# A change to a kernel

A Trainium2 kernel in raw Bass. Each change is traced through the code before it is run; then its result is given, and at the end why.

## The inputs

From the reference program:

~~~python
D_MODEL = 1024
BATCH = 1
SEQ = 1024
DEPTH = 1
N_MIXERS = 2
N_ATTN_LAYERS = (DEPTH + N_MIXERS - 1) // N_MIXERS
N_SSM_LAYERS = DEPTH // N_MIXERS
ATTN_HEAD_DIM = 64
ATTN_HEADS = D_MODEL // ATTN_HEAD_DIM
Q_BLOCK = 128
SSM_EXPAND = 2
SSM_D_INNER = SSM_EXPAND * D_MODEL
SSM_HEAD_DIM = 64
SSM_HEADS = SSM_D_INNER // SSM_HEAD_DIM
SSM_GROUPS = 8
SSM_STATE = 128
SSM_CONV = 4
SSM_CHUNK = 128
SSM_XBC = SSM_D_INNER + 2 * SSM_GROUPS * SSM_STATE
FFN_DIM = 2816
FFN_CONV = 3
PLE_DIM = 256
LN_EPS = 1e-5
RMS_EPS = 1e-5
DEEPNORM_ALPHA = (2 * DEPTH) ** 0.25
DEEPNORM_BETA = (8 * DEPTH) ** -0.25
RET_HEADS = 4
RET_HEAD_DIM = D_MODEL // 2 // RET_HEADS
RET_WIDTH = RET_HEADS * RET_HEAD_DIM
RET_CHUNK = 128
DN_HEADS = 4
DN_HEAD_DIM = D_MODEL // 2 // DN_HEADS
DN_WIDTH = DN_HEADS * DN_HEAD_DIM
DN_CHUNK = 64
CONV_WIDTH = 4
ROPE_THETA = 10000.0
N_GROUPS = 4
EXPERTS_PER_GROUP = 8
N_EXPERTS = N_GROUPS * EXPERTS_PER_GROUP
TOP_K = 2
D_EXPERT = D_MODEL // 2
N_MOD = 6
def setup_inputs(seed=0):
    out = dict(first_inputs(seed))
    for name, value in second_inputs(seed + 1).items():
        if name != "x":
            out[name + "_2"] = value
    return out
def setup_inputs(seed=0):
    import zlib
    import numpy as np
    out = dict(_drawn_inputs(seed))
    spreads = {}
    factors = {'ffn_conv_b': 3.982,
     'ple_b_gate': 8.0,
     'norm1_w_2': 3.395,
     'dn_norm_w_2': 6.807,
     'norm2_w_2': 2.821,
     'b_group_2': 8.701,
     'b_expert_2': 8.0,
     'final_norm_w_2': 26.423}
    for name, (base, spread) in spreads.items():
        noise = np.random.default_rng([zlib.crc32(name.encode()), seed]).standard_normal(out[name].shape)
        drawn = base * np.exp(spread * noise) if base else spread * noise
        out[name] = __import__('jax').numpy.asarray(drawn.astype(out[name].dtype))
    for name, factor in factors.items():
        out[name] = (out[name] * factor).astype(out[name].dtype)
    return out
~~~

## The kernel

This version passes the check below. Parts that the changes do not touch are left out, as marked.

~~~python
import itertools
from contextlib import ExitStack
import numpy as np
import concourse.bass as bass
from concourse import mybir
F32 = mybir.dt.float32
F32R = mybir.dt.float32r
BF16 = mybir.dt.bfloat16
I32 = mybir.dt.int32
U32 = mybir.dt.uint32
ALU = mybir.AluOpType
ACT = mybir.ActivationFunctionType
AX_X = mybir.AxisListType.X
ds = bass.ds
P = 128
T = 1024
D = 1024
TT = T // P
DT = D // P
# ... lines 20 to 29 left out
EPS = 1e-6
MH = 4
MHD = 128
MW = MH * MHD
QKV = 3 * MW // P
N_MOD = 6
GROUPS = 4
PER_GROUP = 8
EXPERTS = GROUPS * PER_GROUP
# ... lines 39 to 67 left out
THIN = 32
TILES = P // THIN
FCHUNK = T // TILES
ROUTE_THIN = 64
# ... lines 72 to 80 left out
SCALE = HD ** -0.5
# ... lines 82 to 88 left out
def stage_attention(nc, d, m):
    with ExitStack() as ctx:
        def sb(name, shape, dt=F32):
            return ctx.enter_context(nc.sbuf_tensor(name, shape, dt))
        def sem(name):
            return nc.alloc_semaphore(name)
# ... lines 95 to 107 left out
        inv = sb("inv", [P, 4])
# ... lines 109 to 127 left out
        scored, maxed, exped, inverted, normed = (sem(n) for n in (
# ... lines 129 to 132 left out
        ps = m.ps
# ... lines 134 to 423 left out
        def _(act):
            def qk_copy(p, j, h, bank):
                return act.activation(qk[:, p % 2, j, h * HALF:(h + 1) * HALF], ps[:, bank, :], ACT.Copy,
                                      scale=(SCALE if j == 0 else 1.0))
# ... lines 428 to 504 left out
def turn_tile(pe, ps, bank, rows, ident):
    for k in range(DT):
        ins = pe.transpose(ps[:, bank + k // 4, (k % 4) * P:(k % 4 + 1) * P], rows[:, k * P:(k + 1) * P],
                           ident)
    return ins
def two_banks(ps, bank):
    return ps[:, bank:bank + 2, :].rearrange("p b (k n) -> p (b k) n", n=P)
class Norm:
    def __init__(self, sb, sem, name):
        self.stats = sb(name + "_stats", [P, TT, 2, 6])
        self.mean = sb(name + "_mean", [P, TT, 2])
        self.std = sb(name + "_std", [P, TT, 2])
# ... lines 517 to 519 left out
        self.var_done, self.rooted = sem(name + "_var_done"), sem(name + "_rooted")
        self.inverted, self.normed = sem(name + "_inverted"), sem(name + "_normed")
        self.scaled, self.shifted = sem(name + "_scaled"), sem(name + "_shifted")
# ... lines 523 to 547 left out
    def normalise(self, dve, row, t):
        dve.wait_ge(self.rooted, t + 1)
        dve.reciprocal(self.std[:, t, 1:2], self.std[:, t, 0:1]).then_inc(self.inverted, 1)
        dve.scalar_tensor_tensor(row, row, self.mean[:, t, 0:1], self.g[:], ALU.subtract, ALU.mult
                                 ).then_inc(self.scaled, 1)
        dve.wait_ge(self.inverted, t + 1)
        dve.wait_ge(self.scaled, t + 1)
        dve.scalar_tensor_tensor(row, row, self.std[:, t, 1:2], self.b[:], ALU.mult, ALU.add
                                 ).then_inc(self.shifted, 1)
# ... lines 557 to 562 left out
def stage_attention_out(nc, d, m):
    with ExitStack() as ctx:
        def sb(name, shape, dt=F32):
            return ctx.enter_context(nc.sbuf_tensor(name, shape, dt))
        def sem(name):
            return nc.alloc_semaphore(name)
# ... lines 569 to 574 left out
        spilled = sem("ao_x1_spilled")
        ps = m.ps
# ... lines 577 to 652 left out
def stage_ffn_up(nc, d, m):
    with ExitStack() as ctx:
        def sb(name, shape, dt=F32):
            return ctx.enter_context(nc.sbuf_tensor(name, shape, dt))
        def sem(name):
            return nc.alloc_semaphore(name)
        TAPS = 3
# ... lines 660 to 668 left out
        ps = m.ps
# ... lines 670 to 707 left out
        def _(act):
            act.wait_ge(taps_loaded, 32)
            with act.Fori(0, FT // 2) as i:
                for s in range(2):
# ... lines 712 to 714 left out
                    act.activation(conv[:, s, :], g_of(s), ACT.Identity, bias=bias[:, ds(c, 1)],
                                   scale=taps[:, ds(c, 1), TAPS - 1]).then_inc(tap2, 1)
# ... lines 717 to 735 left out
class PerLayerInput:
# ... lines 737 to 743 left out
        self.d, self.m, self.ps = d, m, m.ps
        self.w, self.wp, self.pT, self.bg, self.z, self.c, self.wa, self.nw, self.square = m.ple_tiles
        self.loaded = [sem(f"ple_loaded{n}") for n in range(NH)]
        self.p_loaded, self.rows_loaded, self.c_loaded = sem("ple_p_loaded"), sem("ple_rows_loaded"), sem("c_loaded")
        self.a_loaded = [sem(f"ada_loaded{n}") for n in range(N_MOD)]
        self.ada = [sem(f"ada_step{n}") for n in range(N_MOD)]
        self.summed, self.biased, self.gated, self.scaled, self.added = (
            sem("ple_" + n) for n in ("summed", "biased", "gated", "scaled", "added"))
# ... lines 752 to 754 left out
        self.squared = sem("norm1_squared")
# ... lines 756 to 817 left out
    def on_scalar(self, act, turn_out):
# ... lines 819 to 824 left out
        def square_tile(t):
# ... lines 826 to 828 left out
            act.activation(self.square[:], self.m.res[:, t, :], ACT.Square, accum_out=self.m.norm1_ss[:, t:t + 1]
                           ).then_inc(self.squared, 1)
# ... lines 831 to 844 left out
    def on_vector(self, dve):
        dve.wait_ge(self.rows_loaded, 16)
# ... lines 847 to 857 left out
        def norm_scale(j):
            scale = self.m.mod[:, (3 * j + 1) * D:(3 * j + 2) * D]
# ... lines 860 to 862 left out
        for i in range(NH * TT):
# ... lines 864 to 878 left out
            dve.tensor_tensor(self.z[:, i % 2], self.z[:, i % 2], self.ps[:, b + 1, :], ALU.mult).then_inc(self.scaled, 1)
            dve.wait_ge(self.scaled, i + 1)
            dve.tensor_tensor(self.m.res[:, t, cols], self.m.res[:, t, cols], self.z[:, i % 2], ALU.add
                              ).then_inc(self.added, 1)
def stage_ffn_down_and_input(nc, d, m):
    with ExitStack() as ctx:
        def sb(name, shape, dt=F32):
            return ctx.enter_context(nc.sbuf_tensor(name, shape, dt))
        def sem(name):
            return nc.alloc_semaphore(name)
# ... lines 889 to 900 left out
        ps = m.ps
# ... lines 902 to 929 left out
        def _(sp):
# ... lines 931 to 936 left out
            sp.dma_start(norm.g[:], d["ln_ffn_g"].partition_broadcast(P)).then_inc(g_loaded, 16)
            sp.dma_start(norm.b[:], d["ln_ffn_b"].partition_broadcast(P)).then_inc(g_loaded, 16)
# ... lines 939 to 956 left out
        def _(act):
            def high(half, s, k, before, first, last):
                if not (isinstance(before, int) and before == 0):
                    act.wait_ge(multiplied[s], before)
                act.activation(h_high[:, s], m.hT[:, at(k), half * HALF:(half + 1) * HALF]
                               .rearrange("p a t -> p (a t)"), ACT.Copy).then_inc(h_high_done[s], 1)
                act.wait_ge(loaded[s], 16 * before + 16)
                act.activation(w_high[:, s], w[:, s], ACT.Copy).then_inc(w_high_done[s], 1)
            act.dma_start(m.res[:], d["x1_rows"]).then_inc(x1_loaded, 16)
            def turn_out(t):
                act.wait_ge(x_turned, t + 1)
                act.activation(m.xT[:, :, t * P:(t + 1) * P], two_banks(ps, 2 * min(t, BACK - 1)),
                               ACT.Copy).then_inc(x_turned_out, 1)
# ... lines 970 to 995 left out
        def _(pe):
# ... lines 997 to 1010 left out
            def turn(t):
                pe.wait_ge(norm.shifted, t + 1)
# ... lines 1013 to 1016 left out
                turn_tile(pe, ps, 2 * min(t, BACK - 1), m.res[:, t, :], m.ident[:]).then_inc(x_turned, 1)
# ... lines 1018 to 1021 left out
        def _(dve):
# ... lines 1023 to 1027 left out
            def add_back(half, t):
                for n in range(NH):
                    row = m.res[:, half * BACK + t, n * HALF:(n + 1) * HALF]
# ... lines 1031 to 1036 left out
            def measure(t):
                dve.wait_ge(added, NH * (t + 1))
                norm.moments(dve, m.res[:, t, :], t)
            def norm_between(i, s):
                if s == 0:
                    measure(i - 1)
                else:
                    norm.normalise(dve, m.res[:, i - 1, :], i - 1)
# ... lines 1045 to 1049 left out
                    dve.wait_ge(g_loaded, 32)
            add_back(1, 0)
            measure(BACK)
            for t in range(1, BACK):
                add_back(1, t)
            for t in range(1, BACK):
                measure(BACK + t)
# ... lines 1057 to 1078 stand in the diff
            act.wait_ge(meaned, 1)
            act.activation(ss[:], ss[:], ACT.Sqrt).then_inc(rooted, 1)
            for t in range(TT):
                act.wait_ge(turned, t + 1)
                act.activation(m.xT[:, :, t * P:(t + 1) * P], two_banks(m.ps, 2 * (t % 2)), ACT.Copy
                               ).then_inc(turned_out, 1)
        @block.vector
        def _(dve):
            dve.tensor_scalar(ss[:], ss[:], 1.0 / D, EPS, ALU.mult, ALU.add).then_inc(meaned, 1)
            dve.wait_ge(rooted, 1)
            dve.reciprocal(inv[:], ss[:]).then_inc(inverted, 1)
            dve.wait_ge(inverted, 1)
            for t in range(TT):
# ... lines 1092 to 1099 stand in the diff
                dve.tensor_tensor(h[:, s], h[:, s], shift, ALU.add).then_inc(shifted, 1)
        @block.tensor
        def _(pe):
            for t in range(TT):
                pe.wait_ge(shifted, t + 1)
                if t >= 2:
                    pe.wait_ge(turned_out, t - 1)
# ... lines 1107 to 1134 stand in the diff
        def sb(name, shape, dt=F32):
            return ctx.enter_context(nc.sbuf_tensor(name, shape, dt))
        def sem(name):
            return nc.alloc_semaphore(name)
        F = MHD // 2
        w, wab = m.w_rows, m.w_ab
        ab_cols = sb("ab_cols", [P, FCHUNK])
# ... lines 1142 to 1161 left out
        ps = m.ps
# ... lines 1163 to 1165 left out
        block = ctx.enter_context(nc.Block())
# ... lines 1167 to 1174 left out
        def _(sp):
            sp.dma_start(rows[:, 0, :], d["dt_bias"].partition_broadcast(P)).then_inc(loaded, 16)
            sp.dma_start(rows[:, 1, :], d["a_log"].partition_broadcast(P)).then_inc(loaded, 16)
            sp.dma_start(pos[:], d["positions"]).then_inc(pos_loaded, 16)
            sp.dma_start(freq[:], d["freq"].partition_broadcast(P)).then_inc(pos_loaded, 16)
# ... lines 1180 to 1187 left out
            sp.dma_start(w[:, 0], d["w_rows"][2]).then_inc(reloaded, 16)
# ... lines 1189 to 1196 left out
        def _(pe):
# ... lines 1198 to 1207 left out
            pe.wait_ge(m.rows_loaded, 48)
            thin_group(pe, ps[:, 6, 0:FCHUNK], wab, m.xT, TILES).then_inc(ab_summed, 1)
# ... lines 1210 to 1239 left out
        def _(act):
            def high(s):
# ... lines 1242 to 1244 left out
                act.activation(x_high[:, s % 2], m.xT[:, k, :], ACT.Copy).then_inc(x_high_done, 1)
                if s == 0:
                    act.wait_ge(m.rows_loaded, 48)
                if s == 2 * DT:
                    act.wait_ge(reloaded, 16)
                act.activation(w_high[:, s % 2], w[:, c % 2, k, :], ACT.Copy).then_inc(w_high_done, 1)
            def evict(c):
                for t in range(0, TT, 2):
                    evict_ready(act, c, t)
                    act.activation(m.r_rows[c][:, t, :], ps[:, t, :], ACT.Copy).then_inc(out[0], 1)
            for s in range(STEPS):
                high(s)
                if s == 1:
                    act.wait_ge(ab_summed, 1)
                    act.activation(ab_cols[:], ps[:, 6, 0:FCHUNK], ACT.Copy).then_inc(ab_out, 1)
                    act.wait_ge(ab_turned, 1)
                    for h in range(2):
                        act.activation(ab[:, h::2, :], ps[:, 7, h * P:(h + 1) * P]
                                       .rearrange("p (j c) -> p j c", c=THIN)[:, :, 0:2 * MH],
                                       ACT.Copy).then_inc(ab_done, 1)
                if s == 3:
                    act.wait_ge(gate_step, 3)
                    act.activation(soft[:], soft[:], ACT.Exp, scale=-1.0).then_inc(exped, 1)
# ... lines 1268 to 1362 left out
TAPS = 4
NORMED = 2 * MH
def stage_retention_and_cols(nc, d, m):
    with ExitStack() as ctx:
        def sb(name, shape, dt=F32):
            return ctx.enter_context(nc.sbuf_tensor(name, shape, dt))
        def sem(name):
            return nc.alloc_semaphore(name)
# ... lines 1371 to 1384 left out
        square = sb("l2_square", [P, T])
# ... lines 1386 to 1396 left out
        squared, picked, rooting, rooted, inverted, stored = (sem("l2_" + n) for n in (
# ... lines 1398 to 1400 left out
        ps = m.ps
# ... lines 1402 to 1609 left out
def stage_delta(nc, d, m):
    with ExitStack() as ctx:
        def sb(name, shape, dt=F32):
            return ctx.enter_context(nc.sbuf_tensor(name, shape, dt))
        def sem(name):
            return nc.alloc_semaphore(name)
# ... lines 1616 to 1631 left out
        stepped, spread, shifted, grown_exp = (two("dn_" + n) for n in (
# ... lines 1633 to 1648 left out
        ps = m.ps
# ... lines 1650 to 1715 left out
        def _(dve):
# ... lines 1717 to 1721 left out
            def mean(ss, done):
                dve.tensor_scalar(ss, ss, 1.0 / MHD, EPS, ALU.mult, ALU.add).then_inc(done, 1)
# ... lines 1724 to 1816 left out
        def _(act):
# ... lines 1818 to 1823 left out
            def square_retention(row):
                if row:
                    act.wait_ge(r_squared, row)
                for h in range(MH):
                    ins = act.activation(junk[:, h, :], m.r_norm[:, row, head(h)], ACT.Square,
                                         accum_out=r_inv[:, row, h:h + 1])
                ins.then_inc(r_squared, 1)
            def square_delta(row):
# ... lines 1832 to 1836 left out
                for h in range(MH):
                    ins = act.activation(junk[:, h, :], m.qkv[:, h, row * P:(row + 1) * P], ACT.Square,
                                         accum_out=m.d_inv[:, row, h:h + 1])
                ins.then_inc(d_squared, 1)
            def scale_retention(row):
                act.wait_ge(r_inverted, 1)
                for h in range(MH):
                    ins = act.activation(m.r_norm[:, row, head(h)], m.r_norm[:, row, head(h)], ACT.Copy,
                                         scale=r_inv[:, row, h:h + 1])
                ins.then_inc(r_scaled, 1)
            def beside_gate(i, n):
# ... lines 1848 to 1854 left out
                if i == 1 and n == 7:
                    act.wait_ge(r_meaned, 1)
                    act.activation(r_inv[:], r_inv[:], ACT.Sqrt).then_inc(r_rooted, 1)
                if i == LAST and n == 7:
                    act.wait_ge(d_meaned, 1)
                    act.activation(m.d_inv[:, 0:EARLY, :], m.d_inv[:, 0:EARLY, :], ACT.Sqrt).then_inc(d_rooted, 1)
            for i in range(CHUNK_PAIRS):
                for s in range(2):
                    act.wait_ge(shifted[s], 3 * i + 1)
                    act.activation(t[s]["qg"], bank(s, 0), ACT.Exp).then_inc(grown_exp[s], 1)
                for s in range(2):
                    act.wait_ge(shifted[s], 3 * i + 3)
# ... lines 1867 to 1872 left out
                for level in range(1, LEVELS):
                    for s in range(2):
# ... lines 1875 to 1877 left out
                        act.activation(t[s]["y"], bank(s, 0), ACT.Copy).then_inc(y_out[s], 1)
# ... lines 1879 to 1881 left out
                for s in range(2):
                    act.wait_ge(wT_sum[s], i + 1)
                    act.activation(t[s]["y"], bank(s, 0), ACT.Copy, scale=-1.0).then_inc(wT_out[s], 1)
                gate_copy(i, 11)
                beside_gate(i, 11)
                for s in range(2):
                    act.wait_ge(v_sum[s], i + 1)
                    act.activation(t[s]["X"], bank(s, 1), ACT.Copy).then_inc(v_out[s], 1)
# ... lines 1890 to 1895 left out
        def _(pe):
# ... lines 1897 to 1920 left out
            for i in range(CHUNK_PAIRS):
# ... lines 1922 to 1936 left out
                for s in range(2):
                    pe.wait_ge(shifted[s], 3 * i + 1)
# ... lines 1939 to 1951 left out
                for level in range(LEVELS):
                    for s in range(2):
# ... lines 1954 to 1958 left out
                        for h in range(MH):
                            moving = m.ident[:] if level == 0 else t[s]["W"][:, head(h)]
# ... lines 1961 to 1991 left out
                for s in range(2):
# ... lines 1993 to 2004 left out
                                    [(t[s]["qg"][:, head(h)], state[:, head(h)]),
                                     (t[s]["scores"][:, head(h)], t[s]["X"][:, head(h)])])
                    ins.then_inc(o_sum[s], 1)
                    for h in range(MH):
                        ins = pe.matmul(bank(s, 0)[:, head(h)], t[s]["ktail"][:, head(h)],
                                        t[s]["X"][:, head(h)], start=True, stop=True)
# ... lines 2011 to 2017 stand in the diff
        def sem(name):
            return nc.alloc_semaphore(name)
        LATE = (TT - 2, TT - 1)
        w = m.w_mix
        junk = sb("d_norm_square", [P, 2, MH, MHD])
        squared, meaned, rooted, inverted, scaled, d_gated = (sem("d_late_" + n) for n in (
# ... lines 2024 to 2033 stand in the diff
        block = ctx.enter_context(nc.Block())
        @block.sync
        def _(sp):
# ... lines 2037 to 2046 stand in the diff
                if t in LATE:
                    pe.wait_ge(d_gated, t - LATE[0] + 1)
# ... lines 2049 to 2059 stand in the diff
                    pe.wait_ge(turned_out, t + 1)
                if t == 0:
                    pe.wait_ge(m.mix_loaded[n], 16)
                if i >= 4:
# ... lines 2064 to 2069 stand in the diff
                for h in range(MH):
                    ins = act.activation(junk[:, j, h, :], m.qkv[:, h, t * P:(t + 1) * P], ACT.Square,
                                         accum_out=m.d_inv[:, t, h:h + 1])
                ins.then_inc(squared, 1)
            act.wait_ge(meaned, 1)
            act.activation(m.d_inv[:, LATE[0]:, :], m.d_inv[:, LATE[0]:, :], ACT.Sqrt).then_inc(rooted, 1)
            for t in range(TT):
# ... lines 2077 to 2090 stand in the diff
            dve.wait_ge(rooted, 1)
            dve.reciprocal(late, late).then_inc(inverted, 1)
            dve.wait_ge(inverted, 1)
            for j, t in enumerate(LATE):
                for h in range(MH):
                    raw = m.qkv[:, h, t * P:(t + 1) * P]
                    ins = dve.scalar_tensor_tensor(raw, raw, m.d_inv[:, t, h:h + 1], m.dn_norm_w[:],
                                                   ALU.mult, ALU.mult)
                ins.then_inc(scaled, 1)
            for j, t in enumerate(LATE):
                gate = m.mixed[:, t, MW:2 * MW]
                dve.wait_ge(scaled, j + 1)
                dve.tensor_tensor(heads_of(gate), heads_of(gate), m.qkv[:, 0:MH, t * P:(t + 1) * P], ALU.mult
                                  ).then_inc(d_gated, 1)
            for i in range(NH * TT):
                t, n = i // NH, i % NH
                cols = slice(n * HALF, (n + 1) * HALF)
                if i == 0:
# ... lines 2109 to 2114 stand in the diff
                dve.tensor_tensor(part[:, i % 2], ps[:, 4 + i % 4, :], gate1[:, cols], ALU.mult
                                  ).then_inc(gated, 1)
# ... lines 2117 to 2122 stand in the diff
            return ctx.enter_context(nc.sbuf_tensor(name, shape, dt))
        def sem(name):
            return nc.alloc_semaphore(name)
        C = GROUPS + EXPERTS
        FAR = 64.0
        w, bias, ids, iota = m.w_route, m.route_bias, m.token_ids, m.iota
        log_cols = sb("logit_cols", [P, HALF])
        logits = sb("logits", [P, TT, C])
        g_top, g_sum, g_prob = sb("g_top", [P, TT]), sb("g_sum", [P, TT]), sb("g_prob", [P, TT])
        g_exp = sb("g_exp", [P, TT, GROUPS])
        g_hot = sb("g_hot", [P, TT, GROUPS])
        chosen = sb("chosen", [P, TT, EXPERTS])
# ... lines 2135 to 2139 left out
        second = sb("second", [P, TT])
        hot = sb("hot", [P, TOP, TT, EXPERTS])
        both = sb("both_hot", [P, TT, EXPERTS])
        place = sb("place", [P, TT, EXPERTS])
        carry = sb("route_carry", [P, TT + 1, EXPERTS])
        blocks = sb("expert_blocks", [P, EXPERTS])
        ends = sb("expert_ends", [P, 2, EXPERTS])
        slot_f = sb("slot_f", [P, TOP, TT])
        before_end = sb("before_end", [P, BLOCKS - EXPERTS, EXPERTS])
        owner = sb("owner_f", [P, BLOCKS])
        base = sb("place_base", [P, TT, EXPERTS])
        second_on = sb("second_on", [P, EXPERTS])
# ... lines 2152 to 2155 left out
        loaded = m.route_loaded
# ... lines 2157 to 2159 left out
        both_ready, shifted = sem("route_both_ready"), sem("route_shifted")
        cols_summed, cols_out = sem("route_cols_summed"), sem("route_cols_out")
        ps = m.ps
        block = ctx.enter_context(nc.Block())
# ... lines 2164 to 2172 left out
        def _(pe):
            pe.wait_ge(loaded, 80)
            thin_group(pe, ps[:, 0, :], w, m.xT, NH).then_inc(cols_summed, 1)
            pe.wait_ge(cols_out, 1)
            for q in range(HALF // P):
                ins = pe.transpose(ps[:, 4, q * P:(q + 1) * P], log_cols[:, q * P:(q + 1) * P], m.ident[:])
# ... lines 2179 to 2181 left out
            pe.matmul(ps[:, 1, 0:TT * EXPERTS], m.before[:], flat, start=True, stop=True)
            pe.matmul(ps[:, 2, 0:TT * EXPERTS], m.ones[:], flat, start=True, stop=True).then_inc(ranked, 1)
# ... lines 2184 to 2191 left out
        def _(act):
            act.wait_ge(cols_summed, 1)
            act.activation(log_cols[:], ps[:, 0, :], ACT.Copy).then_inc(cols_out, 1)
            act.wait_ge(shifted, 1)
            act.activation(g_exp[:], g_exp[:], ACT.Exp).then_inc(exped, 1)
            act.wait_ge(shifted, 2)
            act.activation(second[:], second[:], ACT.Exp).then_inc(exped, 1)
        @block.vector
        def _(dve):
# ... lines 2201 to 2224 left out
            dve.tensor_tensor(g_exp[:], lg, along(g_top[:], GROUPS), ALU.subtract).then_inc(shifted, 1)
# ... lines 2226 to 2237 left out
            dve.tensor_tensor(second[:], e_top[:, 1, :], e_top[:, 0, :], ALU.subtract).then_inc(shifted, 1)
# ... lines 2239 to 2302 left out
def stage_experts(nc, d, m):
    with ExitStack() as ctx:
        def sb(name, shape, dt=F32):
            return ctx.enter_context(nc.sbuf_tensor(name, shape, dt))
        def sem(name):
            return nc.alloc_semaphore(name)
# ... lines 2309 to 2327 left out
        indexed, gathered, stored = (two("moe_" + n) for n in ("indexed", "gathered", "stored"))
# ... lines 2329 to 2333 left out
        ps = m.ps
# ... lines 2335 to 2506 left out
        def _(dve):
# ... lines 2508 to 2520 left out
            def copy_out(b, o, nth):
                dve.wait_ge(stored[o], 16 * nth + 16)
# ... lines 2523 to 2545 left out
            for s in range(2):
                dve.memset(opened[:, s:s + 1], 0.0).then_inc(stored[s], 16)
# ... lines 2548 to 2552 left out
def stage_final(nc, d, m, out):
    with ExitStack() as ctx:
        def sb(name, shape, dt=F32):
            return ctx.enter_context(nc.sbuf_tensor(name, shape, dt))
        def sem(name):
            return nc.alloc_semaphore(name)
        DEEP = 4
        y = [[sb(f"y{j}{s}", [P, D]) for s in range(DEEP)] for j in range(TOP)]
        square = sb("fin_square", [P, 2, D])
        ss = sb("fin_ss", [P, TT])
        std = sb("fin_std", [P, TT])
        inv = sb("fin_inv", [P, TT])
        w = sb("fin_w", [P, D])
        gathered = [sem(f"fin_gathered{s}") for s in range(DEEP)]
        loaded, first, gated, added, squared, meaned, rooted, inverted, normed, stored = (
            sem("fin_" + n) for n in ("loaded", "first", "gated", "added", "squared", "meaned",
# ... lines 2569 to 2581 left out
        def _(dve):
            def normalize(t):
                dve.wait_ge(squared, t + 1)
                dve.tensor_scalar(ss[:, t:t + 1], ss[:, t:t + 1], 1.0 / D, EPS, ALU.mult, ALU.add
                                  ).then_inc(meaned, 1)
                dve.wait_ge(rooted, t + 1)
                dve.reciprocal(inv[:, t:t + 1], std[:, t:t + 1]).then_inc(inverted, 1)
                dve.wait_ge(inverted, t + 1)
# ... lines 2590 to 2592 left out
            for t in range(TT):
# ... lines 2594 to 2598 left out
                dve.tensor_tensor(m.res[:, t, :], m.res[:, t, :], y[0][s][:], ALU.add).then_inc(added, 1)
# ... lines 2600 to 2603 left out
        def _(act):
# ... lines 2605 to 2609 left out
            for t in range(TT):
# ... lines 2611 to 2613 left out
                if t >= 2:
                    act.wait_ge(squared, t - 1)
                act.activation(square[:, t % 2], m.res[:, t, :], ACT.Square, accum_out=ss[:, t:t + 1]
                               ).then_inc(squared, 1)
                act.wait_ge(meaned, t + 1)
                act.activation(std[:, t:t + 1], ss[:, t:t + 1], ACT.Sqrt).then_inc(rooted, 1)
        @block.sync
        def _(sp):
            sp.dma_start(w[:], d["final_norm_w"].partition_broadcast(P)).then_inc(loaded, 16)
            for t in range(TT):
                sp.wait_ge(normed, t + 1)
                sp.dma_start(out[:, t, :], m.res[:, t, :]).then_inc(stored, 16)
            sp.wait_ge(stored, 16 * TT)
# ... lines 2627 to 2629 left out
def retention_tables():
    log_gamma = np.log1p(-(2.0 ** (-5.0 - np.arange(MH))))
    j, i = np.meshgrid(np.arange(P), np.arange(P), indexing="ij")
    scale = MHD ** -0.5
# ... lines 2634 to 2650 left out
def build_program(nc, d, out):
    with ExitStack() as ctx:
        m = Memory()
        m.ps = ctx.enter_context(nc.psum_tensor("ps", [P, 8, HALF], F32))
        m.consts = ctx.enter_context(nc.sbuf_tensor("consts", [P, P * len(CONSTS)], F32))
        m.consts_loaded = ctx.enter_context(nc.semaphore("consts_loaded"))
        m.ident, m.ones, m.upto, m.before, m.ahead = (
            m.consts[:, n * P:(n + 1) * P] for n in range(len(CONSTS)))
        def sb(stack, name, shape, dt=F32, side=None):
            return stack.enter_context(nc.sbuf_tensor(name, shape, dt, side=side))
# ... lines 2661 to 2665 left out
def first_block(nc, d, m, sb, ctx):
    right = ExitStack()
    with ExitStack() as s1:
        middle_block_tiles(m, sb, s1)
    with ExitStack() as s1:
# ... lines 2671 to 2674 left out
        m.w_attn_out_loaded = s1.enter_context(nc.semaphore("w_attn_out_loaded"))
        with nc.cleanup_on_exit():
            stage_attention(nc, d, m)
        m.res = sb(s1, "res0", [P, TT, D])
        m.x_high = sb(right, "x1T_high", [P, DT, T], F32R, "right")
        m.x_low = sb(right, "x1T_low", [P, DT, T], F32R, "right")
        m.w_up = sb(right, "w_up", [P, DT, 2 * P], F32, "right")
        m.w_up_high = sb(right, "w_up_high", [P, 2, DT, P], F32R, "right")
        m.w_up_low = sb(right, "w_up_low", [P, 2, DT, P], F32R, "right")
        m.up_loaded = right.enter_context(nc.semaphore("up_loaded"))
        m.w_up_high_done, m.w_up_split, m.up_multiplied = (
            [right.enter_context(nc.semaphore(f"up_{n}{j}")) for j in range(2)]
            for n in ("w_high_done", "w_split", "multiplied"))
        with nc.cleanup_on_exit():
            stage_attention_out(nc, d, m)
    with ExitStack() as s1:
        m.mod = m.mod_first
        m.hT = sb(s1, "hT", [P, FT, T])
        m.w_down = sb(s1, "w_down", [P, 2, D])
        m.down_loaded = [s1.enter_context(nc.semaphore(f"down_loaded{s}")) for s in range(2)]
        with nc.cleanup_on_exit():
            stage_ffn_up(nc, d, m)
        right.close()
        m.res = sb(ctx, "res", [P, TT, D], F32, "right")
        m.xT = sb(ctx, "xT", [P, DT, T], F32, "right")
        with nc.cleanup_on_exit():
            stage_ffn_down_and_input(nc, d, m)
def middle_block_tiles(m, sb, stack):
# ... lines 2703 to 2708 left out
    m.norm1_ss = sb(stack, "norm1_ss", [P, TT])
# ... lines 2710 to 2717 left out
    square = sb(stack, "norm1_square", [P, D])
    m.ple_tiles = w, wp, pT, bg, z, c, wa, nw, square
def second_block(nc, d, m, sb, out, ctx):
    ahead = ExitStack()
    with ExitStack() as s1:
        rq = m.rq
        sb(s1, "r_rows_kept", [P, TT * MW + TT * MHD + 6 * TT * MH])
        flat = m.res[:].rearrange("p t n -> p (t n)")
        m.r_rows = [rq, flat[:, 0:TT * MW].rearrange("p (t n) -> p t n", n=MW),
                    flat[:, TT * MW:].rearrange("p (t n) -> p t n", n=MW)]
        with ExitStack() as s2:
            sb(s2, "mod_first_kept", [P, N_MOD * D + TT])
            m.rows_loaded = s2.enter_context(nc.semaphore("rows_loaded"))
            m.w_rows = sb(s2, "w_rows", [P, 2, DT, HALF])
            m.w_ab = sb(s2, "w_ab", [P, DT, THIN])
            m.w_cols = sb(ahead, "w_cols", [P, 2, DT, P], F32, "right")
            m.ret_tables = sb(ahead, "ret_tables", [P, 3, MW], F32, "right")
            m.ret_kdecay = sb(ahead, "ret_kdecay", [P, MH], F32, "right")
            m.dn_taps = sb(ahead, "dn_taps", [P, QKV, TAPS], F32, "right")
            m.l2_pick = sb(ahead, "l2_pick", [P, NORMED, THIN], F32, "right")
            m.l2_scale = sb(ahead, "l2_scale", [2 * THIN, 1], F32, "right")
            m.cols_loaded = [ahead.enter_context(nc.semaphore(f"cols_loaded{c}")) for c in range(2)]
# ... lines 2740 to 2746 stand in the diff
            stage_retention_and_cols(nc, d, m)
        ahead.close()
        m.mixed = sb(s1, "mixed", [P, TT, D])
        m.d_inv = sb(s1, "d_inv", [P, TT, MH])
        m.dn_norm_w = sb(s1, "dn_norm_w", [P, MHD])
        m.r_norm = rq
        m.w_mix = [rq[:].rearrange("p a n -> p (a n)").rearrange("p (k n) -> p k n", k=DT),
                   m.qkv[:, 2 * MH:3 * MH, :].rearrange("p c (b n) -> p (c b) n", b=NH)]
        m.mix_loaded = [s1.enter_context(nc.semaphore(f"mix_loaded{n}")) for n in range(NH)]
# ... lines 2756 to 2771 stand in the diff
        m.owner = sb(s1, "owner", [P, BLOCKS], I32)
        m.last_pair = sb(s1, "last_pair", [P, 1], I32)
        m.slot_token = sb(s1, "slot_token", [P, BLOCKS + 2], U32)
        m.raw_up = sb(s1, "moe_raw_up", [P, UPS, D])
        m.raw_down = sb(s1, "moe_raw_down", [P, HT, D])
        m.up_loaded = [nc.alloc_semaphore(f"moe_up_loaded{n}") for n in range(UPS)]
        m.down_loaded = [nc.alloc_semaphore(f"moe_down_loaded{k}") for k in range(HT)]
# ... lines 2779 to 2786 left out
def l2_tables():
    n = 2 * MH
    pick = np.broadcast_to(np.eye(n, THIN, dtype=np.float32)[None], (P, n, THIN))
    scale = np.where(np.arange(THIN) < MH, MHD ** -0.5, 1.0).astype(np.float32)
    return np.ascontiguousarray(pick), np.ascontiguousarray(np.tile(scale, 2).reshape(2 * THIN, 1))
# ... lines 2792 to 2803 left out
def kernel(**inputs):
# ... lines 2805 to 2810 left out
    arrays = {
        "x": rows_of(a["x"][0]),
        "xT": cols_of(a["x"][0]),
# ... lines 2814 to 2862 left out
    d["res_rows"] = nc.dram_tensor("res_rows", (P, TT, D), F32, kind="Internal").ap()
    d["mod_row"] = nc.dram_tensor("mod_row", (1, N_MOD * D), F32, kind="Internal").ap()
    d["l2_rows"] = nc.dram_tensor("l2_rows", (2 * MH, T), F32, kind="Internal").ap()
    d["h2_rows"] = nc.dram_tensor("h2_rows", (T, D), F32, kind="Internal").ap()
# ... lines 2867 to 2870 left out
~~~

## The check

Each version is built for the chip and then run in the instruction-level simulator with its race detector on. The run must end, and the outputs must be finite and agree with the reference within bounds. A version can fail by a data race, a semaphore race, a deadlock, NaN or inf, wrong values, a read of memory that it has not written, or a refusal by the build. The simulator fills memory that was never written with NaN and refuses most reads of bytes that still belong to an earlier tile. The race detector takes semaphore waits and drains, with what follows from them, as order. Queue order serves between TensorE's matmuls and transposes, except in the row-tile case below; on another engine it does not order a compute instruction's write after an earlier compute instruction's read, whatever the distance. It also counts as data races, when nothing orders them, two engines on one PSUM bank and 32-partition quadrant, reads included; two matmuls from different row tiles of one tiling mode into one bank and quadrant; and two Pool instructions in which different Q7 cores both read or both write the same 16 partitions, the cores being counted from each operand's start partition. A wait on an engine's compute instruction covers its earlier compute instructions. Most reads of SBUF or PSUM bytes last written under another tensor's name are refused, padding included.

## Change 1, to the kernel above

~~~diff
--- before.py
+++ after.py
@@ -1057,22 +1057,21 @@
                 norm.normalise(dve, m.res[:, BACK + t - 1, :], BACK + t - 1)
             norm.normalise(dve, m.res[:, TT - 1, :], TT - 1)
             ple.on_vector(dve)
-def stage_modulated_norm(nc, d, m, name, second):
+def stage_modulated_norm(nc, d, m):
     with ExitStack() as ctx:
         def sb(name, shape, dt=F32):
             return ctx.enter_context(nc.sbuf_tensor(name, shape, dt))
         def sem(name):
             return nc.alloc_semaphore(name)
-        ss = m.norm2_ss if second else m.norm1_ss
+        name = "norm1"
+        ss = m.norm1_ss
         inv = sb(name + "_inv", [P, TT])
         h = sb(name + "_h", [P, 2, D])
         meaned, rooted, inverted, scaled, shifted = (
             sem(name + "_" + n) for n in ("meaned", "rooted", "inverted", "scaled", "shifted"))
         turned, turned_out = sem(name + "_turned"), sem(name + "_turned_out")
-        stored = [sem(name + "_stored0"), sem(name + "_stored1")]
         spilled = sem(name + "_spilled")
-        j = 3 if second else 0
-        shift, scale = m.mod[:, j * D:(j + 1) * D], m.mod[:, (j + 1) * D:(j + 2) * D]
+        shift, scale = m.mod[:, 0:D], m.mod[:, D:2 * D]
         block = ctx.enter_context(nc.Block())
         @block.scalar
         def _(act):
@@ -1092,8 +1091,6 @@
                 s = t % 2
                 if t >= 2:
                     dve.wait_ge(turned, t - 1)
-                    if second:
-                        dve.wait_ge(stored[s], 16 * (t // 2))
                 dve.scalar_tensor_tensor(h[:, s], m.res[:, t, :], inv[:, t:t + 1], scale, ALU.mult, ALU.mult
                                          ).then_inc(scaled, 1)
                 dve.wait_ge(scaled, t + 1)
@@ -1107,28 +1104,13 @@
                 turn_tile(pe, m.ps, 2 * (t % 2), h[:, t % 2], m.ident[:]).then_inc(turned, 1)
         @block.sync
         def _(sp):
-            if second:
-                C = GROUPS + EXPERTS
-                sp.dma_start(m.w_route[:], d["w_route"]).then_inc(m.route_loaded, 16)
-                sp.dma_start(m.route_bias[:, 0:GROUPS], d["b_group"].partition_broadcast(P)
-                             ).then_inc(m.route_loaded, 16)
-                sp.dma_start(m.route_bias[:, GROUPS:C], d["b_expert"].partition_broadcast(P)
-                             ).then_inc(m.route_loaded, 16)
-                sp.dma_start(m.token_ids[:], d["token_ids"]).then_inc(m.route_loaded, 16)
-                sp.dma_start(m.iota[:], d["iota"].partition_broadcast(P)).then_inc(m.route_loaded, 16)
-                for t in range(TT):
-                    sp.wait_ge(shifted, t + 1)
-                    sp.dma_start(d["h2_rows"][t * P:(t + 1) * P, :], h[:, t % 2]).then_inc(stored[t % 2], 16)
-                for s in range(2):
-                    sp.wait_ge(stored[s], 16 * (TT // 2))
-            else:
-                for n in range(2):
-                    sp.dma_start(m.w_rows[:, n], d["w_rows"][n]).then_inc(m.rows_loaded, 16)
-                sp.dma_start(m.w_ab[:], d["w_ab"]).then_inc(m.rows_loaded, 16)
-                sp.dma_start(d["mod_row"], m.mod[0:1, :]).then_inc(spilled, 16)
-                for t in range(TT):
-                    sp.dma_start(d["res_rows"][:, t, :], m.res[:, t, :]).then_inc(spilled, 16)
-                sp.wait_ge(spilled, 16 * (TT + 1))
+            for n in range(2):
+                sp.dma_start(m.w_rows[:, n], d["w_rows"][n]).then_inc(m.rows_loaded, 16)
+            sp.dma_start(m.w_ab[:], d["w_ab"]).then_inc(m.rows_loaded, 16)
+            sp.dma_start(d["mod_row"], m.mod[0:1, :]).then_inc(spilled, 16)
+            for t in range(TT):
+                sp.dma_start(d["res_rows"][:, t, :], m.res[:, t, :]).then_inc(spilled, 16)
+            sp.wait_ge(spilled, 16 * (TT + 1))
 ROW_CHUNKS = 3
 def stage_project_rows(nc, d, m):
     with ExitStack() as ctx:
@@ -2011,7 +1993,7 @@
                     ins.then_inc(growth[s], 1)
                     if s == 0:
                         gate_piece(i, 14)
-def stage_mix_out(nc, d, m):
+def stage_mix_out_and_norm(nc, d, m):
     with ExitStack() as ctx:
         def sb(name, shape, dt=F32):
             return ctx.enter_context(nc.sbuf_tensor(name, shape, dt))
@@ -2024,10 +2006,16 @@
             "squared", "meaned", "rooted", "inverted", "scaled", "gated"))
         part = sb("mix_part", [P, 2, HALF])
         square = sb("norm2_square", [P, D])
-        res_squared = sem("norm2_squared")
+        ss, std, inv = (sb("norm2_" + n, [P, TT]) for n in ("ss", "std", "inv"))
+        h2 = m.qkv[:, MH:MH + 2, :]
+        res_squared, res_meaned, res_rooted, res_inverted, res_scaled, res_shifted = (
+            sem("norm2_" + n) for n in ("squared", "meaned", "rooted", "inverted", "scaled", "shifted"))
+        h2_turned, h2_out = sem("norm2_turned"), sem("norm2_turned_out")
+        h2_stored = [sem("norm2_stored0"), sem("norm2_stored1")]
+        shift, scale = m.mod[:, 3 * D:4 * D], m.mod[:, 4 * D:5 * D]
         turned, turned_out, summed, gated, added = (sem("mix_" + n) for n in (
             "turned", "turned_out", "summed", "gated", "added"))
-        mod_loaded, gate_loaded = sem("mix_mod_loaded"), sem("mix_gate_loaded")
+        mod_loaded, gate_loaded, gate2_loaded = sem("mix_mod_loaded"), sem("mix_gate_loaded"), sem("mix_gate2_loaded")
         res_loaded = [sem(f"mix_res_loaded{t}") for t in range(TT)]
         gate1 = m.mod[:, 2 * D:3 * D]
         ps = m.ps
@@ -2037,10 +2025,24 @@
             sp.dma_start(gate1, d["mod_row"][0, 2 * D:3 * D].partition_broadcast(P)).then_inc(gate_loaded, 16)
             for t in range(TT):
                 sp.dma_start(m.res[:, t, :], d["res_rows"][:, t, :]).then_inc(res_loaded[t], 16)
-            for j in (0, 1, 3, 4, 5):
+            for j in (3, 4):
                 sp.dma_start(m.mod[:, j * D:(j + 1) * D],
                              d["mod_row"][0, j * D:(j + 1) * D].partition_broadcast(P)).then_inc(mod_loaded, 16)
-            sp.wait_ge(mod_loaded, 80)
+            sp.dma_start(m.mod[:, 5 * D:], d["mod_row"][0, 5 * D:].partition_broadcast(P)).then_inc(gate2_loaded, 16)
+            C = GROUPS + EXPERTS
+            sp.dma_start(m.w_route[:], d["w_route"]).then_inc(m.route_loaded, 16)
+            sp.dma_start(m.route_bias[:, 0:GROUPS], d["b_group"].partition_broadcast(P)
+                         ).then_inc(m.route_loaded, 16)
+            sp.dma_start(m.route_bias[:, GROUPS:C], d["b_expert"].partition_broadcast(P)
+                         ).then_inc(m.route_loaded, 16)
+            sp.dma_start(m.token_ids[:], d["token_ids"]).then_inc(m.route_loaded, 16)
+            sp.dma_start(m.iota[:], d["iota"].partition_broadcast(P)).then_inc(m.route_loaded, 16)
+            for t in range(TT):
+                sp.wait_ge(res_shifted, t + 1)
+                sp.dma_start(d["h2_rows"][t * P:(t + 1) * P, :], h2[:, t % 2]).then_inc(h2_stored[t % 2], 16)
+            for s in range(2):
+                sp.wait_ge(h2_stored[s], 16 * (TT // 2))
+            sp.wait_ge(gate2_loaded, 16)
         @block.tensor
         def _(pe):
             def turn(t):
@@ -2049,11 +2051,17 @@
                 if t >= 2:
                     pe.wait_ge(turned_out, t - 1)
                 turn_tile(pe, ps, 2 * (t % 2), m.mixed[:, t, :], m.ident[:]).then_inc(turned, 1)
+            def turn_normed(t):
+                pe.wait_ge(res_shifted, t + 1)
+                pe.wait_ge(turned_out, TT)
+                if t >= 2:
+                    pe.wait_ge(h2_out, t - 1)
+                turn_tile(pe, ps, 2 * (t % 2), h2[:, t % 2], m.ident[:]).then_inc(h2_turned, 1)
             for t in range(LATE[0]):
                 turn(t)
             for i in range(NH * TT):
                 t, n = i // NH, i % NH
-                if t == 2 and n == 0:
+                if t == 1 and n == 0:
                     for late in LATE:
                         turn(late)
                 if n == 0:
@@ -2064,6 +2072,9 @@
                     pe.wait_ge(gated, i - 3)
                 group(pe, ps[:, 4 + i % 4, :], [(m.xT[:, k, t * P:(t + 1) * P], w[n][:, k, :])
                                                 for k in range(DT)]).then_inc(summed, 1)
+                if n and t:
+                    turn_normed(t - 1)
+            turn_normed(TT - 1)
         @block.scalar
         def _(act):
             for j, t in enumerate(LATE):
@@ -2077,14 +2088,40 @@
                 act.wait_ge(turned, t + 1)
                 act.activation(m.xT[:, :, t * P:(t + 1) * P], two_banks(ps, 2 * (t % 2)), ACT.Copy
                                ).then_inc(turned_out, 1)
+            def turned_in(t):
+                act.wait_ge(h2_turned, t + 1)
+                act.activation(m.xT[:, :, t * P:(t + 1) * P], two_banks(ps, 2 * (t % 2)), ACT.Copy
+                               ).then_inc(h2_out, 1)
             for t in range(TT):
                 act.wait_ge(added, NH * (t + 1))
                 if t:
                     act.wait_ge(res_squared, t)
-                act.activation(square[:], m.res[:, t, :], ACT.Square, accum_out=m.norm2_ss[:, t:t + 1]
+                act.activation(square[:], m.res[:, t, :], ACT.Square, accum_out=ss[:, t:t + 1]
                                ).then_inc(res_squared, 1)
+                act.wait_ge(res_meaned, t + 1)
+                act.activation(std[:, t:t + 1], ss[:, t:t + 1], ACT.Sqrt).then_inc(res_rooted, 1)
+                if t:
+                    turned_in(t - 1)
+            turned_in(TT - 1)
         @block.vector
         def _(dve):
+            def mean(t):
+                dve.wait_ge(res_squared, t + 1)
+                dve.tensor_scalar(ss[:, t:t + 1], ss[:, t:t + 1], 1.0 / D, EPS, ALU.mult, ALU.add
+                                  ).then_inc(res_meaned, 1)
+            def normalise(t):
+                s = t % 2
+                dve.wait_ge(mod_loaded, 32)
+                dve.wait_ge(res_rooted, t + 1)
+                dve.reciprocal(inv[:, t:t + 1], std[:, t:t + 1]).then_inc(res_inverted, 1)
+                dve.wait_ge(res_inverted, t + 1)
+                if t >= 2:
+                    dve.wait_ge(h2_turned, t - 1)
+                    dve.wait_ge(h2_stored[s], 16 * (t // 2))
+                dve.scalar_tensor_tensor(h2[:, s], m.res[:, t, :], inv[:, t:t + 1], scale, ALU.mult, ALU.mult
+                                         ).then_inc(res_scaled, 1)
+                dve.wait_ge(res_scaled, t + 1)
+                dve.tensor_tensor(h2[:, s], h2[:, s], shift, ALU.add).then_inc(res_shifted, 1)
             late = m.d_inv[:, LATE[0]:, :]
             dve.wait_ge(squared, 2)
             dve.tensor_scalar(late, late, 1.0 / MHD, EPS, ALU.mult, ALU.add).then_inc(meaned, 1)
@@ -2109,6 +2146,8 @@
                     dve.wait_ge(gate_loaded, 16)
                 if n == 0:
                     dve.wait_ge(res_loaded[t], 16)
+                elif t:
+                    normalise(t - 1)
                 dve.wait_ge(summed, i + 1)
                 if i >= 2:
                     dve.wait_ge(added, i - 1)
@@ -2117,6 +2156,10 @@
                 dve.wait_ge(gated, i + 1)
                 dve.tensor_tensor(m.res[:, t, cols], m.res[:, t, cols], part[:, i % 2], ALU.add
                                   ).then_inc(added, 1)
+                if n == 0 and t:
+                    mean(t - 1)
+            mean(TT - 1)
+            normalise(TT - 1)
 def stage_route(nc, d, m):
     with ExitStack() as ctx:
         def sb(name, shape, dt=F32):
@@ -2740,7 +2783,7 @@
             m.ret_loaded, m.taps_loaded, m.l2_loaded = (
                 ahead.enter_context(nc.semaphore(n)) for n in ("ret_loaded", "rc_taps_loaded", "l2_loaded"))
             with nc.cleanup_on_exit():
-                stage_modulated_norm(nc, d, m, "norm1", False)
+                stage_modulated_norm(nc, d, m)
                 stage_project_rows(nc, d, m)
         m.qkv = sb(s1, "qkv", [P, QKV, T])
         with nc.cleanup_on_exit():
@@ -2756,16 +2799,13 @@
         with nc.cleanup_on_exit():
             stage_delta(nc, d, m)
         m.mod = sb(ctx, "mod", [P, N_MOD * D], F32, "right")
-        m.norm2_ss = sb(ctx, "norm2_ss", [P, TT], F32, "right")
+        m.w_route = sb(ctx, "w_route", [P, DT, ROUTE_THIN], F32, "right")
+        m.route_bias = sb(ctx, "route_bias", [P, GROUPS + EXPERTS], F32, "right")
+        m.token_ids = sb(ctx, "token_ids", [P, TT], F32, "right")
+        m.iota = sb(ctx, "iota", [P, P], F32, "right")
+        m.route_loaded = ctx.enter_context(nc.semaphore("route_loaded"))
         with nc.cleanup_on_exit():
-            stage_mix_out(nc, d, m)
-    m.w_route = sb(ctx, "w_route", [P, DT, ROUTE_THIN])
-    m.route_bias = sb(ctx, "route_bias", [P, GROUPS + EXPERTS])
-    m.token_ids = sb(ctx, "token_ids", [P, TT])
-    m.iota = sb(ctx, "iota", [P, P])
-    m.route_loaded = ctx.enter_context(nc.semaphore("route_loaded"))
-    with nc.cleanup_on_exit():
-        stage_modulated_norm(nc, d, m, "norm2", True)
+            stage_mix_out_and_norm(nc, d, m)
     with ExitStack() as s1:
         m.gate = sb(s1, "gate", [P, TOP, TT])
         m.slot = sb(s1, "slot", [P, TOP, TT], U32)
~~~

### Trace

1. Hunks in order.
- `stage_modulated_norm`: `name`/`second` dropped, norm1 only; `stored` and the routing loads leave.
- `stage_mix_out_and_norm`: adds `ss, std, inv`, `h2 = m.qkv[:, MH:MH + 2, :]`, ten semaphores, `shift`/`scale` from `m.mod` columns 3D to 5D.
- SP: loads mod 3 and 4 on `mod_loaded`, 5 on `gate2_loaded`, five routing loads, then eight stores of `h2`.
- PE: `turn_normed` into banks 0-3; late turns moved from t == 2 to t == 1.
- Scalar: per-tile Sqrt and `turned_in`, writing `m.xT`.
- Vector: `mean` and `normalise` woven into the 16 trips.
- `second_block`: routing tiles go to the right side before the mix stage; `norm2_ss` and the separate norm2 stage leave.

2. Does `h2` overlap live data? MH = 4, so `h2` is qkv chunks 4 and 5, each T = 1024 columns, which equals D. Late tiles read chunks `0:MH`; `w_mix[1]` is chunks 8 to 11. `w_mix[0]` lies in `rq`. Chunks 4 and 5 have no other user in this stage, and every read of `h2` follows a `normalise` write under the name qkv. Disjoint.

3. First trips, for deadlock. PE runs `turn(0..5)`; Scalar evicts each. Groups i=0,1 need `turned_out` 1 and `mix_loaded`. At i=2 PE runs `turn(6)`, `turn(7)`, needing `d_gated` 1 and 2, which Vector increments before its 16-trip loop and which depends only on Scalar's squares and root. Scalar then finishes its eight `turned` copies before its square loop. Vector i=0,1 gives `added` 2. Scalar squares tile 0 and waits `res_meaned` 1. Vector i=2 needs `summed` 3 (group 2, after the late turns), then `mean(0)`. Scalar roots. Vector i=3: `normalise(0)` gives `res_shifted` 1 before it waits `summed` 4; PE issues group 3 before `turn_normed(0)`. No cycle there.

4. Middle trips. Scalar t=1 needs `added` 4 (Vector i=3), then `res_meaned` 2 (Vector i=4, after `summed` 5). PE group 4 stands after `turn_normed(0)`, which needs `res_shifted` 1 and `turned_out` 8, both given. Scalar then does `turned_in(0)`, `h2_out` 1. Vector i=7: `normalise(2)` waits `res_rooted` 3, `h2_turned` 1 and `h2_stored[0]` 16. Scalar t=2 gets `added` 6 from i=5, `mean(2)` runs at i=6, and Scalar roots before `turned_in(1)`. PE's `turn_normed(2)` waits `h2_out` 1. All are available.

5. Last trips. Vector i=15: `normalise(6)` gives `res_shifted` 7, then group 15 is consumed and `added` is 16. Scalar t=7 squares after `turned_in(5)`, which needs `h2_turned` 6 from i=13. `mean(7)` gives 8; Scalar roots tile 7, then `turned_in(6)` waits for `turn_normed(6)`, issued after group 15. `normalise(7)` waits `res_rooted` 8, `h2_turned` 6, `h2_stored[1]` 48: tiles 1, 3, 5 stored. `turn_normed(7)` waits `h2_out` 6. `turned_in(7)` ends. The chain is acyclic.

6. Can `normalise` overwrite a slot being read? Slot s at t was read by transpose t-2 and store t-2. `h2_turned >= t - 1` covers the first. Store t-2 is the (t//2)th on `h2_stored[s]`, so `16 * (t // 2)` needs all of it, and store t cannot be issued before `res_shifted` t+1. One DMA at a time is in flight per semaphore, so the partial-increment trap of the Trainium skill's DMA page does not arise. Vector's in-place add waits `res_scaled`; its next write of that slot follows PE's wait on `res_shifted`. Ordered.

7. Same-engine read-after-write on Vector: `normalise` reads `m.res[:, t, :]`, written by two adds. The Vector page warns that the DRAIN does not make this safe. `mean(t)` waits `res_squared` t+1, and Scalar raised that after `added >= NH * (t + 1)`, so both adds are complete. `inv` is covered by `res_inverted`; `ss` by `res_squared`, and then for Scalar by `res_meaned`; `std` by `res_rooted`. Each dependency has a wait.

8. Is `m.xT` overwritten under a matmul? `turned_in(t)` writes columns of tile t. Groups 2t and 2t+1 alone read those columns, and both are issued before `turn_normed(t)`; the wait on `h2_turned` t+1 covers them. Later groups read other tiles. Scalar's own older write of the tile was waited on by PE through `turned_out`, so the rewrite is ordered too.

9. PSUM banks. `turn_normed` uses 0-1 or 2-3; the old contents are cleared by `turned_out` TT, and reuse by `h2_out >= t - 1`, the copy of tile t-2. Groups use `4 + i % 4`; PE waits `gated, i - 3` before refilling. Scalar reads only 0-3, Vector only 4-7. The PSUM page's bank rule is kept.

10. `mod` loads. `mod_loaded` now totals 32 and Vector waits for 32, so both have landed before `scale` or `shift` is read. Columns 0 to 2D are never loaded; their old reader in this half is the norm1 stage, which uses the other `m.mod`, before this tile is allocated. Column 5D on is waited by SP. Uses in the left-out lines of the experts stage are not visible. The product with `scale` and then `shift` at 4D and 3D matches the old j = 3 indices.

11. Routing loads. Five loads make 80, and the route stage waits `loaded, 80` on PE. Their semaphore lives in `ctx`, outside the cleanup scope of this stage. `h2_rows` stores are fully waited at 64 per slot.

12. Space at the mix stage, bytes per partition. Left, as printed: consts 2560, kept 21248, qkv 49152, mixed 32768, `d_inv` 128, `dn_norm_w` 512 = 106368. Stage: junk 4096, part 4096, square 4096, three of 32 = 12384; left total 118752. Right: res 32768, xT 32768, mod 24576, `w_route` 2048, bias 144 (160 if padded to 32), ids 32, iota 512 = 92864. Sum 211616. The SBUF page gives about 208 KiB usable, about 212,800, so about 1,200 remain beside the tiles printed. Lines 2661 to 2665 are left out and could hold another tile; nothing printed shows one. This fits, narrowly.

13. Later stages: the same routing tiles stay live as before, now on the right, while `norm2_ss` is gone, so their totals do not grow. No printed exit order breaks: `mod` entered `ctx` on the right within `s1` in the same manner, and `s1` frees the left only.

14. Operand legality: Scalar's Sqrt and Square are on SBUF; `two_banks` copies go PSUM to SBUF; Vector's `scalar_tensor_tensor` has SBUF inputs that all start at partition 0, so the differing-quadrant hazard is absent. Transposes are F32 with `m.ident`. `h2[:, t % 2]` is [128, 1024], matching the `h2_rows` slice.

15. Weighing: no fault stands. The riskiest new access is `turned_in` rewriting `m.xT` while projections go on, closed by `act.wait_ge(h2_turned, t + 1)` behind both groups of that tile. The residual doubts are the thin space margin and left-out readers of `m.mod`. The forecast is that the version passes.

Verdict before the run: it passes the check (chance of passing: 86 in 100).

### Result

The version passed the check. It also gave the right result on a Trainium2 chip.

## Why change 1 passed

A near version deadlocked:

~~~text
DeadlockException: Deadlock detected!
simulate(): machine quiescent with 11 timeline(s) still parked — deadlock:
  Core 0: PE waits for DVE, DVE waits for ACT, ACT waits for PE.
  The program has branches, so an instruction said to be still to come may never run.
  Core 0: PE is stuck at I-13913 (EventSemaphore, just before kernel.py:507): norm2_shifted (Sem131) is 0 and must be >= 1. DVE I-14258 (TensorTensor, kernel.py:2124) would add 1, but comes 4 instructions after I-14251, where DVE is stuck; 7 more instructions would add to it.
[cut]
~~~

From that version to this one:

~~~diff
--- before.py
+++ after.py
@@ -2062,5 +2062,5 @@
             for i in range(NH * TT):
                 t, n = i // NH, i % NH
-                if t == 2 and n == 0:
+                if t == 1 and n == 0:
                     for late in LATE:
                         turn(late)
~~~

The weak place was the ring PE, Vector, Scalar around the first transposed tile of `h2`. Scalar must finish all eight `act.wait_ge(turned, t + 1)` copies before its first square of `m.res`. Vector's `mean(0)` waits `res_squared` 1, and `normalise(0)` comes after it. PE's `turn_normed(0)`, issued after group i = 3, waits `res_shifted` 1 and `turned_out` 8. So turns 6 and 7 must precede `turn_normed(0)`. `if t == 1 and n == 0:` issues them at i = 2.

The near version has `t == 2`, which puts them at i = 4, behind `turn_normed(0)`. Only six turns are then issued. Its message has PE stuck on `norm2_shifted`, 0 where 1 is needed, and says DVE waits for ACT and ACT for PE. Scalar is likely parked on `turned` 7 and Vector on `res_squared` 1; the cut message does not name those waits.

The deciding rule comes from the code: program order on each queue plus these waits. The simulator run and the chip run both passed for the printed version; the near version on a chip is not run.

The trace in hindsight. Step 3 decided it: it placed `turn(6)` and `turn(7)` at i = 2, before `turn_normed(0)`, and noted that Scalar finishes eight copies before its square loop. It did not try the old position of the late turns, which the near run shows to be fatal. Recounted: waits of 16, 48 and 64 on the stores and 80 on the routing loads all stand. Step 12 rested partly on left-out allocation lines, and step 10 left unseen readers of `m.mod` open; the pass settles both for the checker, and the chip's right result agrees.

To carry over. When work of a later stage is woven into an engine's loop, check that every earlier-phase instruction another engine must consume before it can feed the new waits is issued ahead of the first of those waits.
